# A change to a kernel

A Trainium2 kernel in raw Bass. Each change is traced through the code before it is run; then its result is given, and at the end why.

## The inputs

From the reference program:

~~~python
D_MODEL = 1024
BATCH = 1
SEQ = 512
DEPTH = 2
D_CONV = D_MODEL
CONV_WIDTH = 3
RET_HEADS = 4
RET_QK_DIM = 128
RET_V_DIM = 256
RET_QK = RET_HEADS * RET_QK_DIM
RET_V = RET_HEADS * RET_V_DIM
CHUNK = 128
ROPE_BASE = 10000.0
D_FF = 4 * D_MODEL
EPS = 1e-6
MAX_START = 1024
IN_SIZES = (D_CONV, D_CONV, D_CONV, RET_QK, RET_QK, RET_V, RET_V, D_MODEL, D_MODEL)
D_IN = 3 * D_CONV + 2 * RET_QK + 2 * RET_V + 2 * D_MODEL
DEPTH_2 = 1
MEM_LEN = 256
NSA_HEADS = 8
NSA_KV_HEADS = 2
NSA_HEAD_DIM = 64
NSA_REP = NSA_HEADS // NSA_KV_HEADS
CMP_BLOCK = 32
CMP_STRIDE = 16
SEL_BLOCK = 64
N_SELECT = 16
WINDOW = 512
Q_BLOCK = 128
NSA_WIDTH = NSA_HEADS * NSA_HEAD_DIM
KV_WIDTH = NSA_KV_HEADS * NSA_HEAD_DIM
GMLP_WIDTH = 256
GMLP_GROUPS = 4
GMLP_CHUNK = 128
CONV_WIDTH_2 = 256
CONV_TAPS = 31
MIX_WIDTH = NSA_WIDTH + GMLP_WIDTH + CONV_WIDTH_2
IN_WIDTH = sum(IN_SPLITS)
XATTN_HEADS = 4
XATTN_HEAD_DIM = D_MODEL // XATTN_HEADS
D_FF_2 = 2816
FFN_CONV_TAPS = 3
NEG_INF = -1e30
def setup_inputs(seed=0):
    out = dict(first_inputs(seed))
    for name, value in second_inputs(seed + 1).items():
        if name != "x":
            out[name + "_2"] = value
    return out
def setup_inputs(seed=0):
    import zlib
    import numpy as np
    out = dict(_drawn_inputs(seed))
    spreads = {}
    factors = {'ret_norm': 6.43,
     'mix_norm_g_2': 3.499,
     'gmlp_ln_g_2': 8.0,
     'gmlp_ln_b_2': 8.0,
     'gmlp_bs_2': 8.0,
     'conv_dw_b_2': 3.565,
     'conv_ln_g_2': 6.051,
     'conv_ln_b_2': 7.83,
     'mix_out_g_2': 3.609,
     'xattn_norm_g_2': 8.0,
     'mem_norm_g_2': 8.0,
     'ffn_norm_g_2': 4.938,
     'ffn_dw_b_2': 4.994,
     'final_norm_g_2': 2.913}
    for name, (base, spread) in spreads.items():
        noise = np.random.default_rng([zlib.crc32(name.encode()), seed]).standard_normal(out[name].shape)
        drawn = base * np.exp(spread * noise) if base else spread * noise
        out[name] = __import__('jax').numpy.asarray(drawn.astype(out[name].dtype))
    for name, factor in factors.items():
        out[name] = (out[name] * factor).astype(out[name].dtype)
    return out
~~~

## The kernel

This version passes the check below. Parts that the changes do not touch are left out, as marked.

~~~python
from contextlib import ExitStack
import numpy as np
import concourse.bass as bass
from concourse import mybir
F32 = mybir.dt.float32
F32R = mybir.dt.float32r
I32 = mybir.dt.int32
ALU = mybir.AluOpType
ACT = mybir.ActivationFunctionType
AX = mybir.AxisListType.X
P = 128
T = 512
D = 1024
KB = D // P
NC = T // P
LAYERS = 2
HEADS = 4
DV = 256
# ... lines 19 to 28 left out
UNITS = 152
LAYER_SPLITS = 72
# ... lines 31 to 37 left out
MEM = 256
# ... lines 39 to 75 left out
S_AT = [(0, 0), (1, 0), (2, 0), (1, S_COLS[1])]
P_AT = [sum(S_COLS[:j]) for j in range(NC)]
def layer_stack_kernel(nc, d, out):
    ctx = ExitStack()
    with ctx:
        def sb(name, shape, dt=F32):
            return ctx.enter_context(nc.sbuf_tensor(name, shape, dt))
        def sem(name):
            return ctx.enter_context(nc.semaphore(name))
        x = sb("x", [P, KB * T])
        raw = [sb(f"raw{i}", [P, KB, P]) for i in range(2)]
        wh = [sb(f"wh{i}", [P, KB, P], F32R) for i in range(4)]
        wl = [sb(f"wl{i}", [P, KB, P], F32R) for i in range(4)]
        with nc.sbuf_tensor("a_f32", [P, 2 * KB * T], F32) as a_f32:
            af = a_f32
        ah, al = sb("ah", [P, KB * T], F32R), sb("al", [P, KB * T], F32R)
# ... lines 92 to 97 left out
        d1, d2 = sb("d1", [P, KB * T]), sb("d2", [P, KB * T])
# ... lines 99 to 115 left out
        mv = sb("mv", [P, NC, 2])
# ... lines 117 to 122 left out
        mean_d = sb("mean_d", [P, P])
# ... lines 124 to 129 left out
        def columns(t, at, n):
            return t[:, at:at + n].rearrange("p (l k) -> p l k", k=KB)
# ... lines 132 to 139 left out
        acc, sq, rstd2 = d2[:, 0:T], d2[:, T:2 * T], d2[:, 2 * T:3 * T]
        cos_r, sin_r = d2[:, 3 * T:4 * T], d2[:, 4 * T:5 * T]
        p_dec = [d1[:, 1280 * i:1280 * (i + 1)] for i in range(2)]
        o_at = [(t[:, at:at + T], t[:, at + T:at + 2 * T]) for t, at in ((d2, 4 * T), (d2, 6 * T), (d1, 2560), (d1, 0))]
        o_sum = d1[:, 2560 + 2 * T:2560 + 3 * T]
# ... lines 145 to 152 left out
        cmp_w1 = [d1[:, i * 2048:(i + 1) * 2048].rearrange("p (n j) -> p n j", j=HD) for i in range(2)]
# ... lines 154 to 164 left out
        part_r = [d1[:, i * T:(i + 1) * T] for i in range(3)]
        part_acc = [d1[:, (3 + i) * T:(4 + i) * T] for i in range(3)]
        part_sq = [d1[:, 6 * T:7 * T], d1[:, 7 * T:8 * T], cf[:, 14 * T:15 * T], cf[:, 15 * T:16 * T]]
        part_x = [tmp2[:], tmp[0][:]]
        mem_vt = cf[:, 10 * T:14 * T]
        xq_t = [d1[:, f * T:(f + 1) * T] for f in range(KB)]
        x_p = bf[:, 0:2 * T].rearrange("p (c m) -> p c m", c=NC)
        x_pt = d2[:, 2 * T:4 * T].rearrange("p (m q) -> p m q", m=2)
        unit_ps = [ctx.enter_context(nc.psum_tensor(f"unit_ps{i}", [P, T], F32)) for i in range(2)]
        aux = ctx.enter_context(nc.psum_tensor("aux", [P, 4, T], F32))
        o_banks = ctx.enter_context(nc.psum_tensor("o_banks", [P, 2, T], F32))
        o_ps = [o_banks[:, i] for i in range(2)]
        stat_ps = aux[:, 3]
        v_ps = [[o_ps[0], o_ps[1], unit_ps[0][:], unit_ps[1][:]], [aux[:, c] for c in range(NC)]]
        ang = d2[:, 3 * T:4 * T]
        def two_k(t):
            return t[:].rearrange("p a b -> p (a b)").rearrange("p (k f) -> p k f", k=2)
        raw_in = [sem(f"raw_in{i}") for i in range(2)]
        w_hi, w_lo, mm, evac = sem("w_hi"), sem("w_lo"), sem("mm"), sem("evac")
        x_in = [sem(f"x_in{i}") for i in range(4)]
        vec_in, const_in, pos_in = sem("vec_in"), sem("const_in"), sem("pos_in")
        ones_set = sem("ones_set")
        in_src, in_hi, in_lo = sem("in_src"), sem("in_hi"), sem("in_lo")
        sq_done, ssq_src, ssq_mm, std_done = sem("sq_done"), sem("ssq_src"), sem("ssq_mm"), sem("std_done")
        ang_done, trig_done = sem("ang_done"), sem("trig_done")
        dve_step = sem("dve_step")
        qk_done, v_out, tok_done = sem("qk_done"), sem("v_out"), sem("tok_done")
        tap_done, gate_done = sem("tap_done"), sem("gate_done")
        s_done, p_done, pv_done, o_out = sem("s_done"), sem("p_done"), sem("pv_done"), sem("o_out")
        v_centred = sem("v_centred")
        o_sq_sum = sem("o_sq_sum")
        o_sq, var_done, o_std, y_done = sem("o_sq"), sem("var_done"), sem("o_std"), sem("y_done")
        vec2_in, c2_in, mem_in = sem("vec2_in"), sem("c2_in"), sem("mem_in")
        win_done, att_v, z_act, gate_tok = sem("win_done"), sem("att_v"), sem("z_act"), sem("gate_tok")
        z_tr, cmp_mm, cmp_gelu, cmp_out = sem("z_tr"), sem("cmp_mm"), sem("cmp_gelu"), sem("cmp_out")
        gm_tr, gm_var, gm_std, gm_ready, ws_ready, mix_mm, mixed = (sem("gm_tr"), sem("gm_var"), sem("gm_std"), sem("gm_ready"),
                                                             sem("ws_ready"), sem("mix_mm"), sem("mixed"))
        mem_sq, mem_rms, mem_scaled, mem_tr, mem_hi, mem_lo = (sem("mem_sq"), sem("mem_rms"), sem("mem_scaled"), sem("mem_tr"),
                                                               sem("mem_hi"), sem("mem_lo"))
        s_att, s_cmp, shift_att, shift_cmp = sem("s_att"), sem("s_cmp"), sem("shift_att"), sem("shift_cmp")
        exp_att, exp_cmp, p_ready, pc_ready = sem("exp_att"), sem("exp_cmp"), sem("p_ready"), sem("pc_ready")
        t_att, pt_ready, o_att, o_taken = sem("t_att"), sem("pt_ready"), sem("o_att"), sem("o_taken")
        cv_sum, cv_mean, cv_cen, cv_sq, cv_sqs, cv_var, cv_std, cv_n, cv_y = (sem(n) for n in (
            "cv_sum", "cv_mean", "cv_cen", "cv_sq", "cv_sqs", "cv_var", "cv_std", "cv_n", "cv_y"))
        part_src, part_sqd, part_sum, part_ms, part_std = (sem(n) for n in ("part_src", "part_sqd", "part_sum", "part_ms", "part_std"))
        src2 = sem("src2")
        mv_tr, mv_ready, gm_ms_out = sem("mv_tr"), sem("mv_ready"), sem("gm_ms_out")
        xs_mm, xs_shift, x_exp, xp_ready, xt_mm, xt_copy, xo_mm = (sem(n) for n in (
            "xs_mm", "xs_shift", "x_exp", "xp_ready", "xt_mm", "xt_copy", "xo_mm"))
        ffn_src, ffn_tap, ffn_pre, ffn_silu = sem("ffn_src"), sem("ffn_tap"), sem("ffn_pre"), sem("ffn_silu")
        gained, rstd_half, fin_x = sem("gained"), sem("rstd_half"), [sem(f"fin_x{i}") for i in range(2)]
        out_st = sem("out_st")
        dve_begun, pe_begun = sem("dve_begun"), sem("pe_begun")
        block = ctx.enter_context(nc.Block())
        def blk(t, f):
            return t[:, bass.ds(f * T, T)]
# ... lines 221 to 225 left out
        def _(sp):
            w_in = d["w_in"].rearrange("l (k p) f -> p (l k) f", p=P)
            w_sq = {n: d[n].rearrange("l (k p) f -> p (l k) f", p=P) for n in ("w_conv_out", "w_ret_out", "w_o", "w_up", "w_down")}
            x_src = d["x"].rearrange("(k p) t -> p k t", p=P)
            x_dst = x[:].rearrange("p (k t) -> p k t", k=KB)
            def load_x(i):
                sp.dma_start(x_dst[:, 2 * i:2 * i + 2], x_src[:, 2 * i:2 * i + 2]).then_inc(x_in[i], 16)
            for l in range(LAYERS):
                for f in range(KB):
                    if l or f > 1:
                        sp.wait_ge(w_lo, l * UNITS + VV + f + 1)
# ... lines 237 to 243 stand in the diff
                        u = l * UNITS + first + f
                        sp.wait_ge(w_lo, u + 1)
                        sp.dma_start(raw[j % 2][:], src[:, bass.ds(k0, KB), bass.ds(f * P + col, P)]).then_inc(raw_in[j % 2], 16)
                    units(sp, n, body)
                k_l = l * KB
                for first, col, n in ((QK, W_IN_COL[QK], 8), (CC, W_IN_COL[CC], 16), (CB, W_IN_COL[CB], 8), (G, W_IN_COL[G], 16)):
                    load(first, w_in, k_l, col, n)
                load(CONV, w_sq["w_conv_out"], k_l, 0)
# ... lines 252 to 260 left out
            sp.wait_ge(in_lo, LAYERS * LAYER_SPLITS)
# ... lines 262 to 270 left out
            for i, name in enumerate(("gmlp_ln_g", "gmlp_ln_b")):
# ... lines 272 to 275 left out
            def load2(u, src, col, n_col=P, k0=0, n_k=KB):
                sp.wait_ge(w_lo, u + 1)
                sp.dma_start(raw[u % 2][:, 0:n_k, 0:n_col], src[:, k0:k0 + n_k, col:col + n_col]).then_inc(raw_in[u % 2], 16)
            def load_units(u0, n, src, col, step=P):
                with sp.Fori(0, n // 4) as i:
                    for j in range(4):
                        u = u0 + j
                        sp.wait_ge(w_lo, i * 4 + (u + 1))
                        sp.dma_start(raw[u % 2][:], src[:, :, bass.ds(i * (4 * step) + (col + j * step), P)]).then_inc(raw_in[u % 2], 16)
            v2 = {n: d[n].rearrange("(k p) f -> p k f", p=P) for n in ("w_in_2", "w_out_2", "wq_2", "wk_2", "wv_2", "wo_2", "up_2", "down_2")}
            for f, col in enumerate(Z_COLS):
                load2(U2 + f, v2["w_in_2"], col)
# ... lines 288 to 293 left out
            def load_pairs(u0, b0, n):
                with sp.Fori(0, n // 2) as i:
                    for j in range(4):
                        u = u0 + j
                        sp.wait_ge(w_lo, i * 4 + (u + 1))
                        sp.dma_start(raw[u % 2][:], v2["up_2"][:, :, bass.ds(i * (2 * P) + ((j % 2) * F2 + (b0 + j // 2) * P), P)]).then_inc(raw_in[u % 2], 16)
            def load_down(u0, b0, n):
                with sp.Fori(0, 2) as i:
                    for j in range(4):
                        u = u0 + j
# ... lines 304 to 312 left out
        def _(pool):
            pool.memset(eps[:, 0:1], EPS)
            pool.memset(eps[:, 1:2], EPS * EPS)
            pool.memset(mean_d[:], 1.0 / D)
            pool.memset(mean_n[:], 1.0 / (NSA_HEADS * HD))
            pool.memset(mean_v[:], 1.0 / DV).then_inc(ones_set, 1)
            pool.sem_inc(w_lo, 2)
            def body(u, j):
                pool.wait_ge(w_hi, u + 1)
                pool.tensor_tensor(wl[j][:], raw[j % 2][:], wh[j][:].bitcast(F32), ALU.subtract).then_inc(w_lo, 1)
            units(pool, U_END // 4 * 4, body)
            for u in range(U_END // 4 * 4, U_END):
                body(u, u % 4)
            pool.wait_ge(gained, KB)
            pool.wait_ge(rstd_half, 1)
            for k in range(KB):
                early = x[:, k * T:k * T + T // 2]
                pool.tensor_tensor(early, early, rstd[:, 0:T // 2], ALU.mult).then_inc(fin_x[0], 1)
        @block.scalar
# ... lines 332 to 341 stand in the diff
            def split_norm(src, g, k):
                act.activation(blk(ah if g[0] == "a" else bh, k), src, ACT.Copy, scale=g[1]).then_inc(in_hi, 1)
                act.activation(sq, src, ACT.Square).then_inc(sq_done, 1)
            def first_split(k):
                act.wait_ge(x_in[k // 2], 16)
                act.activation(blk(ah, k), blk(x, k), ACT.Copy, scale=gains[:, 0, k:k + 1]).then_inc(in_hi, 1)
            def first_square(k):
                act.activation(blk(d1, k), blk(x, k), ACT.Square).then_inc(sq_done, 1)
            act.wait_ge(vec_in, 16)
# ... lines 351 to 369 left out
            act.wait_ge(ones_set, 1)
            def sqrt_ms(n, dst=rstd[:], src=stat_ps, bias=eps[:, 0:1]):
                act.wait_ge(ssq_mm, n)
                act.activation(dst, src, ACT.Sqrt, bias=bias).then_inc(std_done, 1)
            with act.Fori(0, LAYERS) as l:
                u0 = l * UNITS
                def ahead(first, f, j):
                    u = u0 + first + f
                    act.wait_ge(mm, u + 1)
                    split_w_in_loop(u, j)
                def split_w_in_loop(u, j):
                    act.wait_ge(raw_in[j % 2], (u - j % 2) * 8 + 16 * 3)
                    act.activation(wh[j][:], raw[j % 2][:], ACT.Copy).then_inc(w_hi, 1)
                def only_ahead(first, n=KB):
                    units(act, n, lambda f, j: ahead(first, f, j))
                def take_v(g):
                    for h in (2 * g, 2 * g + 1):
                        for c in range(NC):
                            act.activation(v_tok[:, c, h * DV:(h + 1) * DV], v_ps[g][c][:, (h % 2) * DV:(h % 2 + 1) * DV], ACT.Copy,
# ... lines 389 to 397 stand in the diff
                only_ahead(QK, 16)
                def conv_units(f, j):
                    ahead(CU, f, j)
                    act.wait_ge(evac, u0 + CU + f + 3)
                    act.activation(blk(d2, f), blk(d1, f), ACT.Copy, scale=conv_w[:, bass.ds(l * 3 + 2, 1), bass.ds(f, 1)].rearrange("p a b -> p (a b)")).then_inc(tap_done, 1)
                units(act, KB, conv_units)
                def hi_units(first, src0, dst, dst_from=None):
                    def body(f, j):
                        ahead(first, f, j)
                        act.wait_ge(in_src, l * LAYER_SRC + src0 + f + 1)
                        act.activation(blk(dst, f), tmp2[:], ACT.Copy).then_inc(in_hi, 1)
                    units(act, KB, body)
                hi_units(CB, 0, bh)
                for h in range(HEADS):
# ... lines 412 to 414 left out
                    for f in (2 * h, 2 * h + 1):
                        ahead(G, f, f % 4)
                        act.wait_ge(evac, u0 + G + f + 3)
# ... lines 418 to 426 left out
                def ga_units(f, j):
                    ahead(GA, f, j)
                    act.wait_ge(evac, u0 + GA + f + 3)
                    act.activation(blk(d1, f), tmp[j % 2][:], ACT.Sigmoid).then_inc(gate_done, 1)
                units(act, KB, ga_units)
                only_ahead(CONV)
                def gb_units(f, j):
                    ahead(GB, f, j)
                    act.wait_ge(evac, u0 + GB + f + 3)
                    act.activation(blk(cf, f), tmp[j % 2][:], ACT.Sigmoid).then_inc(gate_done, 1)
                    act.activation(blk(bh, f), blk(d2, f), ACT.Copy).then_inc(in_hi, 1)
                units(act, KB, gb_units)
                hi_units(RET, 8, ah)
                def norm_units(first, dst, gain):
                    def body(f, j):
                        ahead(first, f, j)
                        act.wait_ge(evac, u0 + first + f + 3)
# ... lines 444 to 447 left out
                hi_units(UP0, 16, ah)
                hi_units(UP1, 24, ch)
                only_ahead(DN0)
                hi_units(UP2, 32, ah)
# ... lines 452 to 455 left out
            sqrt_ms(LAYERS * 2 + 1, src=aux[:, 2], bias=eps[:, 1:2])
# ... lines 457 to 461 left out
            def loop_ahead(u0, n, body=None):
                with act.Fori(0, n // 4) as i:
                    for j in range(4):
                        u = u0 + j
# ... lines 466 to 468 left out
                        act.activation(wh[slot][:], raw[u % 2][:], ACT.Copy).then_inc(w_hi, 1)
# ... lines 470 to 479 left out
            def z_gate(f, func, dst, lanes=P):
                ahead2(U2 + f)
                act.wait_ge(evac, U2 + f + 3)
                act.activation(dst, tmp[f % 2][0:lanes], func).then_inc(z_act, 1)
# ... lines 484 to 489 left out
            for i in range(2):
                act.wait_ge(cmp_mm, 2 * i + 2)
                for g in range(2):
                    lanes = slice(g * HD, g * HD + HD)
                    act.activation(cmp_hid[i][lanes], aux[lanes, 2 * i + g, 0:N_CMP], ACT.Gelu_apprx_tanh).then_inc(cmp_gelu, 1)
# ... lines 495 to 502 left out
            act.activation(mv[:, :, 1], mv[:, :, 1], ACT.Sqrt, bias=eps[:, 0:1]).then_inc(gm_std, 1)
# ... lines 504 to 516 left out
            def take_t(dst, src):
                act.wait_ge(t_att, pts[0] + 1)
                act.activation(dst, src, ACT.Copy).then_inc(pt_ready, 1)
# ... lines 520 to 561 left out
            for n, k in enumerate(PART_ORDER):
                if n == 3:
                    act.wait_ge(part_ms, 3)
                    act.activation(part_r[0], aux[:, 0], ACT.Sqrt, bias=eps[:, 0:1]).then_inc(part_std, 1)
                act.wait_ge(src2, n + 1)
                act.activation(blk(ah, k), part_x[n % 2], ACT.Copy).then_inc(in_hi, 1)
            for m in range(2):
                for half in range(2):
                    act.wait_ge(mv_tr, 2 * m + half + 1)
                    act.activation(mem_v[:, m, half * T:(half + 1) * T], aux[:, 1 + half] if m else o_ps[half], ACT.Copy).then_inc(mv_ready, 1)
            def norm_units2(first, gain, dst):
                def body(f, j):
                    act.wait_ge(evac, f + (first + 3))
                    act.activation(blk(dst, f), blk(x, f), ACT.Copy, scale=gains2[:, gain, bass.ds(f, 1)]).then_inc(in_hi, 1)
                    act.activation(sq, blk(x, f), ACT.Square).then_inc(sq_done, 1)
# ... lines 577 to 579 left out
            def x_exps(h):
                act.wait_ge(xs_shift, h + 1)
                s_x = aux[:, 2 * (h % 2):2 * (h % 2) + 2].rearrange("p b (c m) -> p (b c) m", m=MEM)
# ... lines 583 to 585 left out
            def x_turned(h):
                for m in range(2):
                    act.wait_ge(xt_mm, 2 * h + m + 1)
                    act.activation(x_pt[:, m], o_ps[m], ACT.Copy).then_inc(xt_copy, 1)
            def x_hi(h):
                for b in range(2):
                    act.wait_ge(xo_mm, 2 * h + b + 1)
                    act.activation(blk(ah, 2 * h + b), aux[:, 2 * (h % 2) + b], ACT.Copy).then_inc(in_hi, 1)
            for f in range(KB):
# ... lines 595 to 598 left out
                elif f >= 2:
# ... lines 600 to 608 left out
            def up_pairs(first, b0, n, dst):
                def tap(f, j):
                    return f
                with act.Fori(0, n // 2) as i:
                    for j in range(4):
# ... lines 614 to 616 left out
                        act.activation(wh[u % 4][:], raw[u % 2][:], ACT.Copy).then_inc(w_hi, 1)
# ... lines 618 to 624 left out
                        else:
                            act.wait_ge(ffn_src, i * 2 + (b0 + j // 2 + 1))
                            act.activation(blk(dst, i * 2 + j // 2), tmp2[:], ACT.Copy).then_inc(in_hi, 1)
            up_pairs(UPG[0], *GROUPS[0], ah)
            up_pairs(UPG[1], *GROUPS[1], bh)
            loop_ahead(DNG[0], KB)
            up_pairs(UPG[2], *GROUPS[2], ah)
            loop_ahead(DNG[1], KB)
            def last_units(f, j):
                act.wait_ge(evac, f + (DNG[2] + 3))
                act.activation(sq, blk(x, f), ACT.Square).then_inc(sq_done, 1)
                act.wait_ge(sq_done, LAYERS * 16 + 3 * KB + f + 1)
                act.activation(blk(x, f), blk(x, f), ACT.Copy, scale=gains2[:, 5, f:f + 1]).then_inc(gained, 1)
# ... lines 638 to 642 left out
        def _(dve):
            step = [0]
            def done(ins):
                step[0] = step[0] + 1
                ins.then_inc(dve_step, 1)
            def wait_step():
                dve.wait_ge(dve_step, step[0])
            dve.sem_inc(evac, 2)
            dve.sem_inc(qk_done, 1)
            def first_lo(k):
                dve.wait_ge(in_hi, k + 1)
                dve.scalar_tensor_tensor(out=blk(al, k), in0=blk(x, k), scalar=gains[:, 0, k:k + 1], in1=blk(ah, k).bitcast(F32),
                                         op0=ALU.mult, op1=ALU.subtract).then_inc(in_lo, 1)
# ... lines 656 to 691 stand in the diff
            done(dve.tensor_scalar(sin[64:128], sin[64:128], -1.0, None, ALU.mult))
            base = step[0]
            STEPS = 66
            with dve.Fori(0, LAYERS) as l:
                u0 = l * UNITS
                begun = l * STEPS + base
                step[0] = begun
                cnt = [0]
                def done_l(ins):
# ... lines 701 to 716 left out
                def unit_done(first, f):
                    dve.wait_ge(mm, u0 + first + f + 1)
                def norm_factor(n):
                    dve.wait_ge(std_done, n)
                    done_l(dve.reciprocal(rstd[:], rstd[:]))
                    wait_l()
                    dve.sem_inc(dve_begun, 1)
                norm_factor(l * 2 + 1)
                dve.sem_inc(evac, KB)
# ... lines 726 to 729 left out
                dve.tensor_reduce(rstd_tok[:], by_tok, AX, ALU.add).then_inc(tok_done, 1)
# ... lines 731 to 733 left out
                for h in range(HEADS):
                    head = v_tok[:, :, h * DV:(h + 1) * DV]
                    dve.wait_ge(v_out, l * 16 + (h + 1) * NC)
                    done_l(dve.tensor_scalar(v_sum[:, h], v_sum[:, h], -1.0 / DV, None, ALU.mult))
                    wait_l()
                    dve.tensor_tensor(head, head, v_sum[:, h].unsqueeze(2).broadcast_to([P, NC, DV]), ALU.add).then_inc(v_centred, 1)
                wait_l()
                dve.sem_inc(dve_begun, 1)
                def rope(f, j, step_done, step_wait):
                    ps = unit_ps[j % 2]
                    unit_done(QK, f)
                    dve.wait_ge(qk_done, l * KB + f + 1)
# ... lines 746 to 748 left out
                    dve.wait_ge(evac, u0 + QK + f + 3)
                    dve.tensor_tensor(blk(cf, f), tmp[0][:], tmp[1][:], ALU.add).then_inc(qk_done, 1)
                loop(KB, 0, rope)
                def c_units(f, j, step_done, step_wait):
                    unit_done(CC, f)
                    dve.tensor_tensor(blk(d1, f), unit_ps[j % 2][:], rstd2, ALU.mult).then_inc(evac, 1)
# ... lines 755 to 757 left out
                def u_units(f, j, step_done, step_wait):
                    unit_done(CU, f)
                    dve.tensor_tensor(blk(d1, f), unit_ps[j % 2][:], blk(d1, f), ALU.mult).then_inc(evac, 1)
                    dve.wait_ge(tap_done, l * KB + f + 1)
                    for shift, n in ((1, 1), (2, 0)):
                        into = d2[:, bass.ds(f * T + shift, T - shift)]
                        step_done(dve.scalar_tensor_tensor(out=into, in0=d1[:, bass.ds(f * T, T - shift)], scalar=tap(n, f), in1=into,
                                                           op0=ALU.mult, op1=ALU.add))
                        step_wait()
                loop(KB, 2, u_units)
                def split_lo(dst_h, dst_l, f, n):
                    dve.wait_ge(in_hi, l * LAYER_SPLITS + KB + n + f + 1)
                    dve.tensor_tensor(blk(dst_l, f), tmp2[:], blk(dst_h, f).bitcast(F32), ALU.subtract).then_inc(in_lo, 1)
                def b_units(f, j, step_done, step_wait):
                    unit_done(CB, f)
                    dve.tensor_tensor(tmp[0][:], unit_ps[j % 2][:], rstd[:], ALU.mult).then_inc(evac, 1)
                    dve.wait_ge(evac, u0 + CB + f + 3)
                    dve.wait_ge(in_lo, l * LAYER_SPLITS + KB + f)
# ... lines 776 to 782 left out
                def decay_scores(h):
# ... lines 784 to 786 left out
                    for n in range(NC):
                        bank, col = S_AT[n]
                        ins = dve.tensor_tensor(p_dec[h % 2][:, P_AT[n]:P_AT[n] + S_COLS[n]], aux[:, bank, col:col + S_COLS[n]],
# ... lines 790 to 795 left out
                def sum_squares(h):
                    dve.wait_ge(o_sq, l * KB + 2 * h + 2)
                    dve.tensor_tensor(tmp2[:], tmp2[:], tmp[0][:], ALU.add).then_inc(o_sq_sum, 1)
                def head_norm(h):
# ... lines 800 to 809 left out
                    for n in range(2):
                        f = 2 * h + n
                        wait_l()
                        ins = dve.tensor_tensor(blk(d2, f), o_at[h][n], blk(d2, f), ALU.mult)
# ... lines 814 to 828 left out
                def gate_units(first, n):
                    def body(f, j, step_done, step_wait):
# ... lines 831 to 833 left out
                        if first == GB:
                            dve.wait_ge(in_hi, l * LAYER_SPLITS + KB + 8 + f + 1)
                            dve.tensor_tensor(blk(bl, f), blk(d2, f), blk(bh, f).bitcast(F32), ALU.subtract).then_inc(in_lo, 1)
# ... lines 837 to 839 left out
                dve.sem_inc(dve_begun, 1)
# ... lines 841 to 1180 left out
            def part_lo(n):
                k = PART_ORDER[n]
                dve.wait_ge(in_hi, IL + n + 1)
# ... lines 1184 to 1192 left out
            def norm_product(first, gain, il, sq_n):
# ... lines 1194 to 1197 left out
                dve.sem_inc(dve_begun, 1)
                with dve.Fori(0, KB // 4) as i:
                    for j in range(4):
                        f = i * 4 + j
                        dve.wait_ge(mm, i * 4 + (first + j + 1))
                        dve.tensor_tensor(blk(x, f), unit_ps[(first + j) % 2][:], blk(x, f), ALU.add).then_inc(evac, 1)
                        dve.wait_ge(in_hi, i * 4 + (il + j + 1))
                        dve.scalar_tensor_tensor(out=blk(cl, f), in0=blk(x, f), scalar=gains2[:, gain, bass.ds(f, 1)],
                                                 in1=blk(ch, f).bitcast(F32), op0=ALU.mult, op1=ALU.subtract).then_inc(in_lo, 1)
                        dve.wait_ge(sq_done, i * 4 + (sq_n + j + 1))
                        dve.wait_ge(dve_step, i * 4 + (base + j))
                        dve.tensor_tensor(acc, acc, sq, ALU.add).then_inc(dve_step, 1)
# ... lines 1210 to 1213 left out
                dve.sem_inc(ssq_src, 1)
# ... lines 1215 to 1230 left out
            def x_lo(h):
                for b in range(2):
                    k = 2 * h + b
                    dve.wait_ge(in_hi, IL + k + 1)
# ... lines 1235 to 1251 left out
            def up_pairs(first, b0, n, dst_h, dst_l):
                go()
                base = count[id(dve_step)]
                dve.sem_inc(dve_begun, 1)
                with dve.Fori(0, n // 2) as i:
                    for j in range(4):
# ... lines 1258 to 1262 left out
                        dve.wait_ge(in_lo, i * 2 + (IL + pair))
                        dve.tensor_tensor(tmp[j % 2][:], unit_ps[u % 2][:], rstd[:], ALU.mult).then_inc(evac, 1)
                        dve.wait_ge(ffn_tap, i * 4 + (2 * b0 + j + 1))
                        for s_, w_, sem_ in ((1, 1, dve_step), (2, 0, dve_step if j % 2 else ffn_pre)):
                            into = part_r[j % 2][:, s_:T]
                            dve.scalar_tensor_tensor(out=into, in0=tmp[j % 2][:, 0:T - s_], scalar=ffn_taps[:, w_, bass.ds(b, 1)], in1=into,
                                                     op0=ALU.mult, op1=ALU.add).then_inc(sem_, 1)
                            if sem_ is dve_step:
                                used += 1
                                dve.wait_ge(dve_step, i * 6 + (base + used))
                        if j % 2:
                            dve.wait_ge(ffn_silu, i * 2 + (pair + 1))
                            dve.tensor_tensor(tmp2[:], part_r[0], part_r[1], ALU.mult).then_inc(ffn_src, 1)
                            dve.wait_ge(in_hi, i * 2 + (IL + pair + 1))
                            dve.tensor_tensor(blk(dst_l, i * 2 + j // 2), tmp2[:], blk(dst_h, i * 2 + j // 2).bitcast(F32), ALU.subtract).then_inc(in_lo, 1)
                count[id(evac)] += 2 * n
                count[id(in_lo)] += n
                count[id(dve_step)] += 3 * n
                last[0] = (in_lo, count[id(in_lo)])
            def down(first):
                go()
                dve.sem_inc(dve_begun, 1)
                with dve.Fori(0, KB // 4) as i:
                    for j in range(4):
# ... lines 1287 to 1290 left out
                        dve.tensor_tensor(blk(x, f), unit_ps[u % 2][:], blk(x, f), ALU.add).then_inc(evac, 1)
                count[id(evac)] += KB
                last[0] = (evac, count[id(evac)])
            up_pairs(UPG[0], *GROUPS[0], ah, al)
            up_pairs(UPG[1], *GROUPS[1], bh, bl)
            down(DNG[0])
            up_pairs(UPG[2], *GROUPS[2], ah, al)
            down(DNG[1])
            go()
            did(dve.memset(acc, 0.0))
            for f in range(KB):
# ... lines 1302 to 1304 left out
                did(dve.tensor_tensor(blk(x, f), unit_ps[u % 2][:], blk(x, f), ALU.add), evac)
                dve.wait_ge(sq_done, SQ + f + 1)
                go()
                did(dve.tensor_tensor(acc, acc, sq, ALU.add))
            go()
            dve.sem_inc(ssq_src, 1)
            dve.wait_ge(std_done, LAYERS * 2 + 5)
            for half in range(2):
                go()
                did(dve.reciprocal(rstd[:, half * T // 2:(half + 1) * T // 2], rstd[:, half * T // 2:(half + 1) * T // 2]), rstd_half)
            dve.wait_ge(gained, KB)
            for k in range(KB):
                late = x[:, k * T + T // 2:(k + 1) * T]
                mult(late, late, rstd[:, T // 2:], fin_x[1])
        @block.tensor
        def _(pe):
# ... lines 1321 to 1326 stand in the diff
                    u = u0 + first + f
                    pe.wait_ge(w_lo, u + 3)
                    pe.wait_ge(evac, u + 1)
                    for k in range(KB):
                        if ready is not None:
                            pe.wait_ge(in_lo, l * LAYER_SPLITS + (ready + k + 1))
                        for n, (w, v) in enumerate(((wh, x_hi), (wh, x_lo), (wl, x_hi))):
                            last = pe.matmul(unit_ps[j % 2][:], w[j][:, k], v[:, k * T:(k + 1) * T],
                                             start=(k == 0 and n == 0), stop=(k == KB - 1 and n == 2))
                    last.then_inc(mm, 1)
                def product(first, x_hi, x_lo, splits=None, n=KB):
                    units(pe, n, lambda f, j: unit(first, f, j, x_hi, x_lo, splits if j == 0 else None))
                def norm_product(n, first, x_hi, x_lo, splits):
                    unit(first, 0, 0, x_hi, x_lo, splits)
                    ssq(n)
                    for f in range(1, KB):
                        unit(first, f, f % 4, x_hi, x_lo)
                def v_unit(f):
# ... lines 1345 to 1372 stand in the diff
                product(CC, ah, al, n=24)
                def scores(h):
                    if h:
                        pe.wait_ge(p_done, l * HEADS + h)
                    for n in range(NC):
                        bank, col = S_AT[n]
                        last = pe.matmul(aux[:, bank, col:col + S_COLS[n]], cf[:, (HEADS + h) * T + n * P:(HEADS + h) * T + (n + 1) * P],
                                         cf[:, h * T + n * P:(h + 1) * T], start=True, stop=True)
                    last.then_inc(s_done, 1)
                def values(h):
# ... lines 1383 to 1386 left out
                    for b in range(2):
                        for n in range(NC):
                            col = h * DV + b * P
                            last = pe.matmul(o_ps[b][:, n * P:T], v_tok[:, n, col:col + P], p_dec[h % 2][:, P_AT[n]:P_AT[n] + S_COLS[n]],
# ... lines 1391 to 1395 left out
                pe.wait_ge(qk_done, l * KB + KB + 1)
                pe.wait_ge(v_out, l * 16 + 16)
                scores(0)
                for h in range(HEADS):
                    unit(G, 2 * h, 2 * h % 4, ah, al)
# ... lines 1401 to 1403 left out
                    unit(G, 2 * h + 1, (2 * h + 1) % 4, ah, al)
                    head_var(h)
                product(GA, ah, al)
                product(CONV, bh, bl, 8)
                product(GB, ah, al)
                product(RET, bh, bl, 16)
                product(WO, ah, al, 24)
                norm_product(l * 2 + 2, UP0, bh, bl, 32)
                product(UP1, bh, bl)
                product(DN0, ah, al, 40)
# ... lines 1414 to 1416 left out
                product(DN2, ah, al, 56)
                product(DN3, ch, cl, 64)
            IL = KB + LAYERS * LAYER_SPLITS
            def run(u, x_hi, x_lo, dst, n_k=KB, n=T, ready=None):
                pe.wait_ge(w_lo, u + 3)
                pe.wait_ge(evac, u + 1)
                for k in range(n_k):
                    if ready is not None:
                        pe.wait_ge(in_lo, ready + k + 1)
                    for q, (w, v) in enumerate(((wh, x_hi), (wh, x_lo), (wl, x_hi))):
                        last = pe.matmul(dst, w[u % 4][:, k], v[:, k * n:(k + 1) * n], start=(k == 0 and q == 0), stop=(k == n_k - 1 and q == 2))
                last.then_inc(mm, 1)
            def loop_units(first, n, x_hi, x_lo, n_k=KB, ready=None, order=None):
                order = order or range(n_k)
                with pe.Fori(0, n // 4) as i:
                    for j in range(4):
# ... lines 1433 to 1435 left out
                        for at, k in enumerate(order):
                            if ready is not None and j == 0:
                                pe.wait_ge(in_lo, ready + at + 1)
                            for q, (w, v) in enumerate(((wh, x_hi), (wh, x_lo), (wl, x_hi))):
                                last = pe.matmul(unit_ps[u % 2][:], w[u % 4][:, k], v[:, k * T:(k + 1) * T],
                                                 start=(at == 0 and q == 0), stop=(at == n_k - 1 and q == 2))
# ... lines 1442 to 1460 left out
            turn(aux[:, 0], tmp[1][:]).then_inc(z_tr, 1)
# ... lines 1462 to 1464 left out
            turn(aux[:, 1], tmp[1][:]).then_inc(z_tr, 1)
            for f in range(7, 12):
                z(f)
            pe.wait_ge(z_act, 3)
# ... lines 1469 to 1493 left out
            for k in range(KB):
                for c in range(2):
                    col = (k % 2) * MEM + c * P
# ... lines 1497 to 1500 left out
            pe.wait_ge(z_act, 7)
# ... lines 1502 to 1507 left out
            turn(aux[:, 2], gm_ws).then_inc(gm_tr, 1)
# ... lines 1509 to 1514 left out
            def mixer_norms(k):
                for step, ready, count, src, done in ((GM_STEP, part_src, 1, part_acc[1], part_ms), (CV_STEP, cv_sum, 1, part_acc[2], cv_mean),
                                                      (CV_STEP + 1, cv_sqs, 1, part_acc[2], cv_var), (CV_STEP + 3, part_src, 2, part_acc[2], part_ms)):
                    if k == step:
                        pe.wait_ge(ready, count)
                        pe.wait_ge(evac, MK + k + 2)
                        pe.matmul(unit_ps[0][:], mean_v[:], src, start=True, stop=True).then_inc(done, 1)
# ... lines 1522 to 1604 left out
            for m in range(2):
                for half in range(2):
                    dst = aux[:, 1 + half] if m else o_ps[half]
                    for q in range(4):
                        col = (half * 4 + q) * MEM + m * P
# ... lines 1610 to 1673 left out
        def _(sp):
# ... lines 1675 to 1739 left out
~~~

## The check

Each version is built for the chip and then run in the instruction-level simulator with its race detector on. The run must end, and the outputs must be finite and agree with the reference within bounds. A version can fail by a data race, a semaphore race, a deadlock, NaN or inf, wrong values, a read of memory that it has not written, or a refusal by the build. The simulator fills memory that was never written with NaN and refuses most reads of bytes that still belong to an earlier tile.

## Change 1, to the kernel above

~~~diff
--- before.py
+++ after.py
@@ -237,7 +237,7 @@
                     k, col = l * KB + f % 4 * 2, W_IN_COL[VV] + f // 4 * T
                     sp.dma_start(two_k(raw[f % 2]), w_in[:, k:k + 2, col:col + T]).then_inc(raw_in[f % 2], 16)
                     if l == 0 and f < 2:
-                        for i in ((1,), (2, 3))[f]:
+                        for i in ((), (2, 3))[f]:
                             load_x(i)
                 def load(first, src, k0, col, n=KB):
                     def body(f, j):
@@ -332,10 +332,13 @@
         def _(act):
             x_src = d["x"].rearrange("(k p) t -> p k t", p=P)
             x_dst = x[:].rearrange("p (k t) -> p k t", k=KB)
+            act.dma_start(x_dst[:, 0:2], x_src[:, 0:2]).then_inc(x_in[0], 16)
             act.dma_start(vectors1[:, 0:V1_END], d["vectors1"]).then_inc(vec_in, 16)
-            act.dma_start(x_dst[:, 0:2], x_src[:, 0:2]).then_inc(x_in[0], 16)
+            act.dma_start(x_dst[:, 2:4], x_src[:, 2:4]).then_inc(x_in[1], 16)
             act.dma_start(tmp2[:].bitcast(I32), d["positions"].to_broadcast([P, T])).then_inc(pos_in, 16)
             act.sem_inc(gate_done, 2)
+            act.wait_ge(ones_set, 1)
+            act.activation(mv[:, 0, 0:1], mean_d[:, 0:1], ACT.Copy).then_inc(z_act, 1)
             def split_w(u, j):
                 act.wait_ge(raw_in[j % 2], 16 * 1 + (u - j % 2) * 8)
                 act.activation(wh[j][:], raw[j % 2][:], ACT.Copy).then_inc(w_hi, 1)
@@ -389,9 +392,9 @@
                                            scale=rstd_tok[:, c:c + 1], accum_out=v_sum[:, h, c:c + 1]).then_inc(v_out, 1)
                 for f in range(KB):
                     ahead(VV, f, f % 4)
-                    if f == 2:
+                    if f == 3:
                         sqrt_ms(l * 2 + 1)
-                    elif f == 3:
+                    elif f == 4:
                         act.wait_ge(tok_done, l + 1)
                         take_v(0)
                 take_v(1)
@@ -656,36 +659,31 @@
             def angle(dst, src, s0, s1, op0, op1=None):
                 wait_step()
                 done(dve.tensor_scalar(dst, src, s0, s1, op0, op1) if op1 else dve.tensor_scalar(dst, src, s0, None, op0))
-            first_lo(0)
-            first_lo(1)
-            dve.wait_ge(ones_set, 1)
+            for k in range(KB):
+                first_lo(k)
+            for k in range(1, KB):
+                dve.wait_ge(sq_done, k + 1)
+                wait_step()
+                done(dve.tensor_tensor(acc, acc if k > 1 else blk(d1, 0), blk(d1, k), ALU.add))
+            wait_step()
+            dve.sem_inc(ssq_src, 1)
             dve.wait_ge(pos_in, 16)
             done(dve.tensor_copy(tmp[0][:], tmp2[:].bitcast(I32)))
             angle(tmp[1][:], tmp[0][:], inv_freq, None, ALU.mult)
             angle(tmp2[:], tmp[1][:], inv_turn, turn, ALU.mult, ALU.add)
             angle(tmp2[:], tmp2[:], float(ROUND), None, ALU.add)
             angle(tmp2[:], tmp2[:], float(-ROUND), None, ALU.add)
-            first_lo(2)
-            first_lo(3)
             src = tmp[1][:]
             for n_pi in (PI_1, PI_2, PI_3):
                 wait_step()
                 done(dve.scalar_tensor_tensor(out=ang, in0=tmp2[:], scalar=float(-n_pi), in1=src, op0=ALU.mult, op1=ALU.add))
                 src = ang
             angle(ang, ang, turn_pi, pi_under, ALU.add, ALU.min)
-            for k in range(4, KB):
-                first_lo(k)
             for dst, half in ((sin, slice(0, HD)), (cos, slice(HD, P))):
                 for lanes in (slice(0, HD), slice(HD, P)):
                     angle(dst[lanes], ang[half], -PI_UNDER, None, ALU.max)
             wait_step()
             dve.sem_inc(ang_done, 1)
-            for k in range(1, KB):
-                dve.wait_ge(sq_done, k + 1)
-                wait_step()
-                done(dve.tensor_tensor(acc, acc if k > 1 else blk(d1, 0), blk(d1, k), ALU.add))
-            wait_step()
-            dve.sem_inc(ssq_src, 1)
             done(dve.tensor_tensor(gains[:, 2 * LAYERS], gains2[:, 0], gains2[:, 6], ALU.mult))
             done(dve.tensor_tensor(gain_sq, gains2[:, 6], gains2[:, 6], ALU.mult))
             dve.wait_ge(trig_done, 2)
@@ -1321,6 +1319,9 @@
             def ssq(n, dst=stat_ps, src=acc):
                 pe.wait_ge(ssq_src, n)
                 pe.matmul(dst, mean_d[:], src, start=True, stop=True).then_inc(ssq_mm, 1)
+            pe.wait_ge(ones_set, 1)
+            for _ in range(18):
+                pe.matmul(aux[:, 0, 0:P], mean_d[:], mean_d[:], start=True, stop=True)
             with pe.Fori(0, LAYERS) as l:
                 u0 = l * UNITS
                 def unit(first, f, j, x_hi, x_lo, ready=None):
@@ -1345,28 +1346,30 @@
                     u, j, group = u0 + VV + f, f % 4, f // 4
                     pe.wait_ge(w_hi, u + 1)
                     k0 = f % 4 * 2
-                    for w, v in ((wh, ah), (wh, al), (wl, ah)):
-                        if w is wl:
+                    steps = [(w, v, k, c) for w, v in ((wh, ah), (wh, al), (wl, ah)) for k in range(2) for c in range(NC)]
+                    if f:
+                        steps.sort(key=lambda step: step[3])
+                    for at, (w, v, k, c) in enumerate(steps):
+                        if f == 0 and at == 2:
+                            pe.wait_ge(evac, u0 + 2)
+                        if f == 4 and (w, v, k, c) == (wh, ah, 0, NC - 1):
+                            pe.wait_ge(std_done, l * 2 + 1)
+                        if v is al:
+                            if group == 0 and (f == 0 or c == 0):
+                                pe.wait_ge(in_lo, l * LAYER_SPLITS + (k0 + k + 1))
+                        elif w is wh:
+                            if group == 0 and (f == 0 or c == 0):
+                                pe.wait_ge(in_hi, l * LAYER_SPLITS + (k0 + k + 1))
+                        elif k == 0 and c == 0:
                             pe.wait_ge(w_lo, u + 3)
-                        for k in range(2):
-                            if v is al and group == 0:
-                                pe.wait_ge(in_lo, l * LAYER_SPLITS + (k0 + k + 1))
-                            elif v is ah and w is wh and group == 0:
-                                pe.wait_ge(in_hi, l * LAYER_SPLITS + (k0 + k + 1))
-                            for c in range(NC):
-                                if f == 0 and k == 0 and c == 2 and w is wh and v is ah:
-                                    pe.wait_ge(evac, u0 + 2)
-                                at = (k0 + k) * T + c * P
-                                last = pe.matmul(v_ps[group][c], v[:, at:at + P], two_k(w[j])[:, k], start=(k0 + k == 0 and w is wh and v is ah),
-                                                 stop=(k0 + k == KB - 1 and w is wl))
+                        col = (k0 + k) * T + c * P
+                        last = pe.matmul(v_ps[group][c], v[:, col:col + P], two_k(w[j])[:, k], start=(k0 + k == 0 and w is wh and v is ah),
+                                         stop=(k0 + k == KB - 1 and w is wl))
                     last.then_inc(mm, 1)
-                for f in range(3):
+                for f in range(KB):
                     v_unit(f)
-                ssq(l * 2 + 1)
-                v_unit(3)
-                pe.wait_ge(std_done, l * 2 + 1)
-                for f in range(4, KB):
-                    v_unit(f)
+                    if f == 3:
+                        ssq(l * 2 + 1)
                 pe.wait_ge(v_out, l * 16 + 8)
                 pe.sem_inc(pe_begun, 1)
                 product(QK, ah, al)
~~~

### Trace

1. Inventory.
- Sync loader: the tuple for `f == 0` becomes empty, so `load_x(1)` leaves that queue; `x_in[2]` and `x_in[3]` stay.
- Scalar prologue: DMAs to `x_in[0]` and `x_in[1]`, a wait on `ones_set`, and a new `activation` from `mean_d[:, 0:1]` to `mv[:, 0, 0:1]` that adds 1 to `z_act`.
- Scalar V loop: `sqrt_ms` moves to f 3, `take_v(0)` to f 4.
- Vector prologue: all `first_lo` first, then the square sums and `ssq_src`, then angles; its `ones_set` wait goes.
- Tensor: 18 warm-up matmuls into `aux[:, 0, 0:P]`.
- `v_unit`: steps sorted by bank for f > 0; the `std_done` wait moves inside f 4; `ssq` follows unit 3.

2. x loads. Does each `x_in[i]` reach 16 exactly once? Index 0 and 1 come from the scalar queue, 2 and 3 from `load_x` at f = 1. `first_split(k)` waits `x_in[k // 2]` for 16. Each semaphore has one DMA, so no partial counts mix. The slices `0:2`, `2:4`, `4:6`, `6:8` are disjoint and cover x.

3. Warm-up matmuls. `mean_d` is written by a pool memset; `ones_set` is incremented by the last of the five memsets. Each core works its own share of partitions in order, and the Trainium skill's GPSIMD reference says an instruction completes when all eight cores are done, so the last memset's increment covers the earlier ones. `pe.wait_ge(ones_set, 1)` precedes the reads. The output is 128 fp32 columns of bank `aux[:, 0]`, with `start=True`. Its next printed write is V group 1, c = 0, on the same engine, which begins with `start=True` at f = 4. Nothing reads between.

4. Vector's lost `ones_set` wait. Does anything there need it? `mean_d` for `ssq` is now covered by the tensor engine's own wait, and `eps` in `sqrt_ms` by scalar's. No printed vector instruction of the prologue reads a pool-set buffer.

5. Vector reorder. For k = 1, `dve.wait_ge(sq_done, 2)`, then acc = d1 block 0 + block 1; for k = 7, `sq_done` 8. `acc` is `d2[:, 0:T]` and `ang` is `d2[:, 3T:4T]`: disjoint, so angles may run while `ssq` reads `acc`. The number of `done` calls is unchanged, so `base` is unchanged. `wait_step` stands before `ssq_src`.
A circular wait is conceivable: vector now needs `sq_done` 8 before it posts `ang_done`. It would close only if scalar waits `ang_done` before its eight squares; that order is in lines 351 to 369, left out. It stays unproved.

6. `v_unit`, f = 0: unsorted, 24 steps. `at` 0 and 1 are c 0 and 1 on `o_ps`; `at == 2` waits `evac` before `unit_ps[0]`. Waits on `in_hi` for k 0 and 1, then on `in_lo`, then `w_lo` at `k == 0 and c == 0`. Same cover as before.
f = 1: sorted by c; bank 0 runs wh·ah k 0,1, wh·al k 0,1, wl·ah k 0,1. Every wait occurs at c = 0, so banks 1 to 3 come after them. `start` is true only for f 0 and f 4 at k = 0, once per bank. `stop` at k0 + k = 7 with `wl` is last in each bank.

7. f = 4: `aux[:, 0]` to `aux[:, 2]` are written before the square root has read `stat_ps = aux[:, 3]`. That is a different bank. The `(wh, ah, 0, 3)` step waits `std_done` l*2+1 before the first write to `aux[:, 3]`.
Could this hang? Scalar at f = 3 waits mm of VV+3, splits the weights four units on, then runs `sqrt_ms` on `ssq_mm`. The tensor engine does unit 3, then `ssq`, then unit 4, whose weights were split at f = 0. Scalar at f = 4 waits mm of unit 4, which needs `std_done`, already posted. Then `tok_done` follows from vector's `norm_factor`. `take_v(0)` reads group 0 banks, complete since unit 3, and `v_out` 8 is awaited before QK. No cycle.

8. The new activation. The operands are legal: SBUF to SBUF, `[P, 1]`; its source is ready by `act.wait_ge(ones_set, 1)`. Its bytes in `mv` have a much later next use.
Its increment needs counting. `z_act` begins at 0, and the other printed producer is `act.activation(dst, tmp[f % 2][0:lanes], func).then_inc(z_act, 1)` in `z_gate`. Printed waits are `pe.wait_ge(z_act, 3)` and `pe.wait_ge(z_act, 7)`; the diff touches neither.
Before: 3 meant the third gate activation had completed, 7 the seventh. After: the prologue contributes one, so 3 is met after the second and 7 after the sixth.

9. Is any compensation printed? No wait value on `z_act` changes in any hunk, and no decrement or clear appears. Since the waits take absolute numbers, every consumer is released one activation early, and that includes any vector wait guarding reuse of `tmp[f % 2]`, if such lines are among those left out.
The scheme fits seven activations: one gate tile, four of gMLP, two of the conv gate. In that case 7 was the exact last one, and no slack covers the loss.

10. What is exposed? The second-block matmuls or turns behind the waits read `z_gate` outputs. With `z_act` at 7 after six, the tensor engine may read the destination of the seventh while scalar is still writing it. Another semaphore could order them incidentally: scalar's later `w_hi` increment, from a later `ahead2`, would follow the seventh activation, and a tensor unit waiting on it would inherit the order. Whether such a unit lies between is in the omitted lines. The same holds at 3, where `z(f)` for f 7 to 11 has just run.
All increments come from one engine in program order, so no wait is met by competing engines; the fault is lost data ordering, not a semaphore race.

11. Weighing. The reordered V units, the bank-wise `std_done` and the warm-up matmuls close. The open place is the stray `z_act` increment: printed waits 3 and 7 now certify one activation fewer than they did. A reader of the last output, or a writer of `tmp`, is then unordered against scalar, and the race detector would report that before any value comparison. The hang of step 5 rests on unseen order and ranks lower. The forecast is a data race in the second block, with a pass possible if other semaphores happen to cover each shifted wait.

Verdict before the run: it fails with a data race (chance of passing: 32 in 100).

### Result

The version failed with a data race.

~~~text
RaceCondition: Single-core race (core 0)
READ(tmp0) without proper synchronization with prior op WRITE(tmp0) which is Activation instruction #648, but this READ is only synchronized with Activation instructions through #643.
Prior Instruction I-4351 : ACT Activation wait:S[evac]>=315 out=[dt.float32@tmp0_set:[[512, 128], [1, 512]]] in=[dt.float32@tmp0_set:[[512, 128], [1, 512]], 0, 1, 0] func=ActivationFunctionType.Sigmoid  update:S[z_act]++1
Current Instruction I-8035 : DVE TensorTensor wait:S[dve_step]>=171 out=[dt.float32@hp0_set+30:[[542, 128], [1, 512]]] in=[dt.float32@c_f32_set+7168:[[8192, 128], [1, 512]], dt.float32@tmp0_set:[[512, 128], [1, 512]]] op=AluOpType.mult  update:S[dve_step]++1
~~~

## Trying a fix

Steps 8 to 10 found it: the prologue's stray `z_act` increment releases consumers one activation early. Here Sigmoid I-4351, #648, writes `tmp0`; vector's I-8035 reads it, ordered only through #643. The repair must restore the count; removing the increment serves every wait.

~~~diff
--- before.py
+++ after.py
@@ -339,5 +339,5 @@
             act.sem_inc(gate_done, 2)
             act.wait_ge(ones_set, 1)
-            act.activation(mv[:, 0, 0:1], mean_d[:, 0:1], ACT.Copy).then_inc(z_act, 1)
+            act.activation(mv[:, 0, 0:1], mean_d[:, 0:1], ACT.Copy)
             def split_w(u, j):
                 act.wait_ge(raw_in[j % 2], 16 * 1 + (u - j % 2) * 8)
~~~

With the increment gone, `z_act` again counts only the gate activations, so waits 3 and 7 and the unprinted ones regain their meaning. The early activation stays. Its write to `mv` now has no increment of its own, but later scalar increments follow it in order, as the last memset's covers the earlier memsets. The run already passed the reordered prologue without a hang. A later fault hidden by this one remains the main risk. Chance of passing: 87 in 100.

The patched version passed the check.

The pass confirms the cause for the simulator; the patched version was not run on a chip. The patch cures the fault: the extra increment is gone, so the reader's wait counts gates alone again, and no order is added. The early `ACT.Copy` stays, without an increment of its own. The forecast's "unprinted ones" are waits in left-out lines, a guess that the run fits.

## Why change 1 failed

On a semaphore that one engine raises by 1 at a time in program order, a wait for n certifies no increment past the first n, whichever instruction made them, and the printed waits on `z_act` name absolute counts. Before the change the n-th increment was the n-th gate's own, which ordered the Sigmoid before its reader, likely through a vector wait that is not printed.

A chip would be exposed too: the Trainium skill's overview says engines run in parallel and synchronize only through semaphores, so the vector read could take `tmp0` before the Sigmoid wrote it; not run.

The trace in hindsight. The forecast was right. Steps 8 and 9 decided it. Step 10 followed the tensor engine's waits, while the reported reader is a vector multiply; step 11 allowed any reader of the last output, and step 9 named a vector wait only as a possibility.

Step 9's "four of gMLP, two of the conv gate" was a guess about left-out lines, and the messages do not settle it.

Step 5's doubt about a circular wait is settled for the simulator: the patched version keeps that vector order and passed. The same pass covers the warm-up matmuls and the sorted V units, which stand in it too, though no run tested them alone.

To carry over. When an added instruction increments an existing semaphore, list every wait on it: with absolute counts, one extra early increment releases each later wait one producer too soon.
